# A change to a kernel

A Trainium2 kernel in raw Bass. Each change is traced through the code before it is run; then its result is given, and at the end why.

## The inputs

From the reference program:

~~~python
D_MODEL = 1024
BATCH = 1
SEQ = 1024
DEPTH = 1
DEC_BATCH = 8
DEC_SEQ = 4
PAST_LEN = 512
PAGE_SIZE = 128
SSM_WIDTH = D_MODEL // 2
SSM_GROUP = 16
N_SSM_GROUPS = SSM_WIDTH // SSM_GROUP
SSM_STATE = 64
N_HEADS = 8
HEAD_DIM = 64
ATTN_WIDTH = N_HEADS * HEAD_DIM
N_IDX_HEADS = 8
IDX_DIM = 64
TOPK_MAX = 256
Q_BLOCK = 128
N_BUCKETS = 32
MAX_DISTANCE = 128
D_FF = 4 * D_MODEL
EPS = 1e-6
IN_SPLITS = (SSM_WIDTH, ATTN_WIDTH, ATTN_WIDTH, ATTN_WIDTH, N_IDX_HEADS * IDX_DIM, IDX_DIM, N_IDX_HEADS, D_MODEL, D_MODEL)
D_IN = SSM_WIDTH + 3 * ATTN_WIDTH + N_IDX_HEADS * IDX_DIM + IDX_DIM + N_IDX_HEADS + 2 * D_MODEL
kernel_name = 'hybrid_s5_dsa_gated_decode_step'
~~~

The reference program's inputs, by name, type and shape:

~~~text
x_prompt: float32 [1, 1024, 1024]
x_sample: float32 [8, 4, 1024]
cache_k: float32 [1, 40, 128, 8, 64]
cache_v: float32 [1, 40, 128, 8, 64]
cache_kidx: float32 [1, 40, 128, 64]
state_ssm_re: float32 [1, 8, 32, 64]
state_ssm_im: float32 [1, 8, 32, 64]
page_table: int32 [8, 4]
rel_bias: float32 [32, 8]
norm1_g: float32 [1, 1024]
w_in: float32 [1, 1024, 4680]
q_norm_g: float32 [1, 64]
k_norm_g: float32 [1, 64]
ssm_a_re: float32 [1, 32, 64]
ssm_a_im: float32 [1, 32, 64]
ssm_log_dt: float32 [1, 32]
ssm_b_re: float32 [1, 32, 64, 16]
ssm_b_im: float32 [1, 32, 64, 16]
ssm_c_re: float32 [1, 32, 16, 64]
ssm_c_im: float32 [1, 32, 16, 64]
ssm_d: float32 [1, 512]
w_glu: float32 [1, 512, 512]
w_ssm_out: float32 [1, 512, 1024]
w_attn_out: float32 [1, 512, 1024]
w_o: float32 [1, 1024, 1024]
norm2_g: float32 [1, 1024]
w_up: float32 [1, 1024, 4096]
w_down: float32 [1, 4096, 1024]
~~~

## The kernel

This version passes the check below. Parts that the changes do not touch are left out, as marked.

~~~python
import math
from contextlib import ExitStack
import numpy as np
import concourse.bass as bass
from concourse import mybir
P = 128
D = 1024
KD = D // P
SEQ = 1024
NB, NS = 8, 4
T = SEQ + NB * NS
NT = SEQ // P + 1
H, HD = 8, 64
AW = H * HD
G, GI, SP_ = 32, 16, 64
GP = G // 2
L = 8
NC = SEQ // L
UC = NC + 1 + 2 * NB
YC = NC + 1 + NB
SC = UC + 1
# ... lines 22 to 27 left out
NBUCK = 32
OFF_U, OFF_Q, OFF_K, OFF_V, OFF_QI, OFF_KI, OFF_G = 0, 512, 1024, 1536, 2048, 2560, 2632
TH = T // 3
# ... lines 31 to 52 left out
def tw(i):
    return P if i < NT - 1 else NB * NS
def bucket_rows():
    rows = np.zeros((NBUCK, 3 * P), np.float32)
# ... lines 57 to 66 left out
def hybrid_kernel(nc, a, outs):
    (y_prompt, y_sample, nk_p, nv_p, nki_p, sre_p, sim_p, nk_s, nv_s, nki_s, sre_s, sim_s) = outs
    ctx = ExitStack()
    psum = ctx.enter_context(nc.psum_tensor("psum", [P, 8, 512], F32))
    def sem(name):
        return nc.alloc_semaphore(name=name)
# ... lines 73 to 81 left out
    def view(off, *dims):
        n = int(np.prod(dims))
        assert off + n <= WORDS
        views[0] += 1
        skip = off % 8
        x = nc.alloc_sbuf_tensor_at(f"view{views[0]}_at{off}", [P, skip + n], F32,
                                    offset=ARENA_AT + 4 * (off - skip))
        return shaped(x[:, skip:skip + n], dims)
# ... lines 90 to 107 left out
    gate_dram = scratch("gate_dram", [2 * D // P, P, T])
    ys_dram = scratch("ys_dram", [G, GI, L, YC])
    small_at = [0]
    def small(*dims):
        v = view(small_at[0], *dims)
        small_at[0] += int(np.prod(dims))
        assert small_at[0] <= 2200
        return v
# ... lines 116 to 125 left out
    hT = view(2200, KD, T)
    W = [view(10648, KD, 512), view(14744, KD, 512)]
    Uc = view(18840, G, UC)
    S = view(23480, 2, GP, SC)
# ... lines 130 to 132 left out
    X0 = 40952
    w_in = a["w_in"].rearrange("l (k p) e -> p (l k) e", p=P)
# ... lines 135 to 148 left out
    lv = small(2, 7, GP)
# ... lines 150 to 157 left out
    with nc.Block() as block:
        x_in = [sem("s1_x_in0"), sem("s1_x_in1")]
        par_loaded = sem("s1_par_loaded")
        w_loaded = sem("s1_w_loaded")
# ... lines 162 to 193 left out
        def _(sp):
            def load_x(i):
                src = a["x_prompt"][0, i * P:(i + 1) * P, :] if i < NT - 1 else \
                    a["x_sample"].rearrange("b t d -> (b t) d")
                sp.dma_start(xt[0:tw(i), i % 2, :], src).then_inc(x_in[i % 2], 16)
            load_x(0)
            load_x(1)
            sp.dma_start(par_in[0:GP, 0, :], a["ssm_a_re"].rearrange("l (g h) p -> (l g) (h p)", h=2)).then_inc(par_loaded, 16)
            sp.dma_start(par_in[0:GP, 1, :], a["ssm_a_im"].rearrange("l (g h) p -> (l g) (h p)", h=2)).then_inc(par_loaded, 16)
            sp.dma_start(dt16[0:GP, :], a["ssm_log_dt"].rearrange("l (g h) -> (l g) h", h=2)).then_inc(par_loaded, 16)
# ... lines 204 to 216 left out
            sp.dma_start(W[0], w_in[:, :, OFF_U:OFF_U + 512]).then_inc(w_loaded, 16)
# ... lines 218 to 243 left out
        def _(pool):
# ... lines 245 to 255 left out
            pool.wait_ge(bt_T, 2 * GP // 4)
            pool.memset(M, 0.0).then_inc(m_zero, 1)
        @block.scalar
        def _(act):
# ... lines 260 to 266 left out
            for r in range(2):
                act.wait_ge(c_T, r + 1)
                for m in range(4):
                    for h in range(2):
                        nc.scalar.activation(
                            CTr[64 * h:64 * h + 64, r, 4 * m:4 * m + 4, :],
                            psum[0:64, 2 + r, m * P:(m + 1) * P].rearrange("p (g h o) -> p g h o", h=2, o=GI)[:, :, h, :],
                            ACT.Copy).then_inc(c_ev, 1)
# ... lines 275 to 282 left out
            for m in range(4):
                for part in range(3):
                    act.wait_ge(u_mm, 3 * m + part + 1)
                    bank = psum[:, (3 * m + part) % 4, :]
                    if part < 2:
                        nc.scalar.activation(uTm[:, m, 4 * part:4 * part + 4, 0:NC],
                                             bank.rearrange("p (t c) -> p t c", c=NC), ACT.Copy).then_inc(u_ev, 1)
                    else:
                        smp = bank[:, 0:NB * NS].rearrange("p (t b) -> p t b", b=NB)
                        nc.scalar.activation(uTm[:, m, 0:NS, NC + 1:NC + 1 + NB], smp, ACT.Copy)
                        nc.scalar.activation(uTm[:, m, NS:L, NC + 1 + NB:UC], smp, ACT.Copy).then_inc(u_ev, 1)
            for n in range(2 * GP // 4):
                act.wait_ge(bt_T, n + 1)
                r, g4 = n % 2, n // 2
                nc.scalar.activation(
                    BT[:, 4 * g4:4 * g4 + 4, :, r, :],
                    psum[:, 4 + n % 2, :].rearrange("p (g h s) -> p g h s", h=2, s=SP_), ACT.Copy).then_inc(bt_ev, 1)
        @block.vector
        def _(dve):
            chain = [0]
            def link(ins):
                chain[0] += 1
                ins.then_inc(dve_chain, 1)
                dve.wait_ge(dve_chain, chain[0])
# ... lines 307 to 322 left out
            v.tensor_copy(relbb[0:NBUCK], relb[0:NBUCK].unsqueeze(2).broadcast_to([NBUCK, H, P])).then_inc(relb_done, 1)
            v.tensor_copy(par_in[0:GP, 2, :].rearrange("q (h s) -> q h s", h=2),
                          dt16[0:GP, :].unsqueeze(2).broadcast_to([GP, 2, SP_])).then_inc(par_ready, 1)
# ... lines 326 to 407 left out
            v.tensor_tensor(Kb[0:GI, :, 0:GI], Kb[0:GI, :, 0:GI], dD, ALU.add).then_inc(kern_ev, 1)
        @block.tensor
        def _(pe):
            mm, tr = nc.tensor.matmul, nc.tensor.transpose
# ... lines 412 to 432 left out
            pe.wait_ge(w_loaded, 16)
# ... lines 434 to 457 left out
            for n in range(G // 4):
                if n >= 4:
                    pe.wait_ge(kern_ev, n - 3)
                for q in range(4):
                    g = 8 * (n // 2) + 2 * q + n % 2
                    half = slice(64 * (g % 2), 64 * (g % 2) + 64)
                    for r in range(2):
                        last = mm(psum[0:GI, n % 4, q * P:(q + 1) * P], Bb[half, r, g // 2, :],
                                  Ct[half, r, g // 2, 0:L, :], start=(r == 0), stop=(r == 1))
                last.then_inc(kern_mm, 1)
            for n in range(2 * GP // 4):
# ... lines 469 to 474 left out
    nc.clear_and_free_semaphores([
        *x_in, par_loaded, w_loaded, ident_done, zeroed, sq_done, mean_done, root_done, x_scaled,
        xT_done, hT_done, par_T, c_T, c_ev, dt_done, act_par, par_ready, u_mm, u_ev, u_st, uc_in,
        tabs, kern_mm, kern_ev, kern_st, m_zero, m_in, bt_T, bt_ev, relb_done, bias_mm, bias_ev,
        *bias_st, dve_chain])
    nc.all_engine_barrier()
# ... lines 481 to 487 stand in the diff
    VSETS = [(h, g0, min(3, GP - g0)) for g0 in range(0, GP, 3) for h in range(2)]
    SET_AT = 1
    INIT_AT = SET_AT + len(VSETS)
    nk = (nk_p.rearrange("l b t h d -> (l b t) (h d)"), nk_s.rearrange("l b t h d -> (l b t) (h d)"))
    nv = (nv_p.rearrange("l b t h d -> (l b t) (h d)"), nv_s.rearrange("l b t h d -> (l b t) (h d)"))
# ... lines 493 to 498 stand in the diff
        s_zero = sem("s2_s_zero")
        mm_done = sem("s2_mm")
# ... lines 501 to 503 left out
        bank_free = sem("s2_bank_free")
        nrm_done = sem("s2_nrm")
        T_done = sem("s2_T")
# ... lines 507 to 514 stand in the diff
        init_ev = sem("s2_init_ev")
        dve_chain = sem("s2_dve_chain")
        def k_stores(n, parity):
            return len([m for m in range(NT, min(n, NQK)) if m % 2 == parity])
        @block.sync
        def _(sp):
            sp.dma_start(W[1], w_in[:, :, OFF_Q:OFF_Q + 512]).then_inc(w_in_sem[1], 16)
# ... lines 522 to 527 stand in the diff
                    sp.dma_start(rows(nk, n - NT), nrm[0:tw(n - NT), n % 2, :]).then_inc(k_st[n % 2], 16)
                sp.wait_ge(T_ev, n + 1)
                i = n % NT
                dst = (qT_dram if n < NT else kT_dram).rearrange("m p t -> p m t")
# ... lines 532 to 545 stand in the diff
        @block.scalar
        def _(act):
            def evac_T(n):
# ... lines 549 to 551 left out
                w = tw(n % NT)
                nc.scalar.activation(stT[:, n % 2, :, 0:w],
                                     psum[:, 3 + n % 2, :].rearrange("p (m t) -> p m t", t=P)[:, :, 0:w],
                                     ACT.Copy, scale=HD ** -0.5 if n < NT else 1.0).then_inc(T_ev, 1)
            for n in range(NQK):
                w = tw(n % NT)
                act.wait_ge(mm_done, n + 1)
                nc.scalar.activation(sqb[0:w, :], psum[0:w, n % 3, :], ACT.Square).then_inc(sq_done, 1)
                act.wait_ge(mean_done, n + 1)
                nc.scalar.activation(msq[0:w, :], msq[0:w, :], ACT.Sqrt).then_inc(root_done, 1)
# ... lines 562 to 573 stand in the diff
            chain = [0]
            def link(ins):
                chain[0] += 1
                ins.then_inc(dve_chain, 1)
                dve.wait_ge(dve_chain, chain[0])
            for n in range(NQK):
                w = tw(n % NT)
                ms = msq[0:w, :]
                dve.wait_ge(sq_done, n + 1)
                link(v.tensor_reduce(ms, sqb[0:w, :].rearrange("p (h d) -> p h d", d=HD), AX.X, ALU.add))
                link(v.tensor_scalar(ms, ms, 1.0 / HD, EPS, ALU.mult, ALU.add))
# ... lines 585 to 593 left out
                ins.then_inc(bank_free, 1)
                dve.wait_ge(bank_free, n + 1)
                g = qg if n < NT else kg
                v.tensor_tensor(out, out, g[0:w, :].unsqueeze(1).broadcast_to([w, H, HD]), ALU.mult).then_inc(nrm_done, 1)
                s = n - SET_AT
                if 0 <= s < len(VSETS):
                    half, g0, cnt = VSETS[s]
                    dve.wait_ge(set_mm, s + 1)
                    for r in range(2):
                        ins = v.tensor_copy(S[64 * half:64 * half + 64, r, g0:g0 + cnt, 1:SC],
                                            psum[64 * r:64 * r + 64, 5 + s % 3, 0:cnt * UC].rearrange("p (g c) -> p g c", c=UC))
                    ins.then_inc(set_ev, 1)
                if n == INIT_AT:
                    dve.wait_ge(init_T, 1)
                    dve.wait_ge(set_ev, len(VSETS))
                    for r in range(2):
                        v.tensor_copy(S[:, r, :, NC + 1:NC + 1 + NB].rearrange("p g b -> p b g"),
                                      psum[:, 5, r * P:(r + 1) * P].rearrange("p (b g) -> p b g", g=GP)).then_inc(init_ev, 1)
        @block.tensor
        def _(pe):
            mm, tr = nc.tensor.matmul, nc.tensor.transpose
            def transposes(n):
                w = tw(n % NT)
                pe.wait_ge(nrm_done, n + 1)
                if n >= 2:
                    pe.wait_ge(T_ev, n - 1)
# ... lines 620 to 641 stand in the diff
                    half, g0, cnt = VSETS[s]
                    if s >= 3:
                        pe.wait_ge(set_ev, s - 2)
                    for q in range(cnt):
                        last = mm(psum[:, 5 + s % 3, q * UC:(q + 1) * UC],
# ... lines 647 to 649 left out
                if n == INIT_AT:
                    pe.wait_ge(set_ev, len(VSETS))
                    pe.wait_ge(st_loaded, 32)
# ... lines 653 to 658 stand in the diff
    sc_off = {}
    at = 0
    for i in range(FIRST, NT - 1):
# ... lines 662 to 667 left out
    all_scores = view(SC_AT, SC_WORDS)
    def scores(i):
        return all_scores[0:tw(i), sc_off[i]:sc_off[i] + keys_of(i)]
    kw = view(46876, NT, HD + H)
    R = view(47524, 2, SEQ)
    scan_t = view(49572, 3, 4, NC)
    pg = view(51108, 2, NPG, HD)
    kbT = view(51620, 2, LS)
    Rb = view(52652, LS)
    wsc = small(NT, H)
    qiS = small(NB, H, NS)
    wsel = small(NB, NB * NS)
    Et = small(NS)
    maskS = small(NS)
    wcol = small(NB)
    pt = small(NB * NPG).bitcast(I32)
    finp = small(2, GP)
# ... lines 685 to 695 stand in the diff
        wcol_in = sem("s3_wcol")
        ki_st = sem("s3_ki_st")
        mm_done = sem("s3_mm")
        ev_done = sem("s3_ev")
# ... lines 700 to 704 left out
        relu_done = sem("s3_relu")
# ... lines 706 to 708 left out
        sqk_done = sem("s3_sqk")
        srelu_done = sem("s3_srelu")
        sacc_done = sem("s3_sacc")
# ... lines 712 to 721 stand in the diff
                sp.dma_start(rows(nki, i), kw[0:tw(i), i, 0:HD]).then_inc(ki_st, 16)
            sp.wait_ge(wsc_done, 1)
            sp.dma_start(wi_dram, wsc[0:NB * NS, NT - 1, :]).then_inc(wi_st, 16)
            sp.wait_ge(wi_st, 16)
            with nc.allow_non_contiguous_dma(reason="256 weights, once"):
# ... lines 727 to 733 stand in the diff
                    sp.wait_ge(pT_done, b - 1)
                for j in range(NPG):
                    page = sp.value_load(pt[0:1, b * NPG + j:b * NPG + j + 1], min_val=0, max_val=n_phys - 1)
                    sp.dma_start(pg[:, b % 2, j, :],
# ... lines 738 to 744 stand in the diff
            tt = nc.gpsimd.tensor_tensor
            chain = [0]
            def link(ins):
                chain[0] += 1
                ins.then_inc(scan_chain, 1)
                pool.wait_ge(scan_chain, chain[0])
            start = [S[:, r, :, NC + 1:NC + 1 + NB] for r in range(2)]
            late = [S[:, r, :, NC + 2 + NB:SC] for r in range(2)]
            a4 = [aps4[:, r, :].unsqueeze(2).broadcast_to([P, GP, NB]) for r in range(2)]
            t1, t2 = (scan_t[:, r].rearrange("p q c -> p (q c)")[:, 0:GP * NB].rearrange("p (g b) -> p g b", b=NB)
                      for r in range(2))
            for r, (x, y, op) in enumerate(((start[0], start[1], ALU.subtract), (start[1], start[0], ALU.add))):
                link(tt(t1, a4[0], x, ALU.mult))
# ... lines 758 to 776 stand in the diff
            for n in range(NT + 12):
                act.wait_ge(mm_done, n + 1)
                if n < NT:
                    w = tw(n)
                    nc.scalar.activation(kw[0:w, n, :], psum[0:w, n % 6, 0:HD + H], ACT.Copy).then_inc(ev_done, 1)
                    act.wait_ge(kT_done, n + 1)
                    for half in range(2):
                        ins = nc.scalar.activation(kiT[64 * half:64 * half + 64, n * P:n * P + w],
                                                   psum[0:HD, 6 + n % 2, 0:w], ACT.Copy)
                    ins.then_inc(kT_ev, 1)
                else:
                    m, t3 = divmod(n - NT, 3)
                    nc.scalar.activation(qiT[:, m, TH * t3:TH * (t3 + 1)], psum[:, n % 6, 0:TH], ACT.Copy).then_inc(ev_done, 1)
            act.wait_ge(ev_done, NT + 12)
            for half in range(2):
                nc.scalar.activation(
                    qiS[0:64].rearrange("p b (m h) t -> p h m b t", h=2)[:, half],
                    qiT[64 * half:64 * half + 64, :, SEQ:T].rearrange("p m (b t) -> p m b t", t=NS),
                    ACT.Copy).then_inc(qiS_done, 1)
            for u, (i, h) in enumerate(UNITS):
# ... lines 797 to 800 left out
                nc.scalar.activation(R[:, u % 2, 0:nk_],
                                     psum[:, 2 * (u % 4):2 * (u % 4) + 2, :].rearrange("p a b -> p (a b)")[:, 0:nk_],
                                     ACT.Relu, scale=HD ** -0.5).then_inc(relu_done, 1)
            for b in range(NB):
# ... lines 805 to 808 left out
                nc.scalar.activation(kbT[0:HD, b % 2, PAST:LS], kiT[0:HD, SEQ + NS * b:SEQ + NS * (b + 1)],
                                     ACT.Copy).then_inc(pT_ev, 1)
# ... lines 811 to 814 left out
                nc.scalar.activation(Rb[0:H * NS, :], qk, ACT.Relu, scale=HD ** -0.5).then_inc(srelu_done, 1)
        @block.vector
        def _(dve):
            v = nc.vector
            chain = [0]
            def link(ins):
                chain[0] += 1
                ins.then_inc(dve_chain, 1)
                dve.wait_ge(dve_chain, chain[0])
            rs = NB * NS
            link(v.tensor_reduce(Et[0:rs, :], ident[0:rs, 0:rs].rearrange("p (h t) -> p t h", t=NS), AX.X, ALU.add))
            link(v.tensor_copy(maskS[0:rs, :], Et[0:rs, :]))
            for t in range(NS - 2, -1, -1):
# ... lines 828 to 838 stand in the diff
                s, r, w = scores(i), R[:, u % 2, 0:nk_], wsc[:, i, h:h + 1]
                if h == 0:
                    v.tensor_scalar(s[:, 0:nk_ - P], r[:, 0:nk_ - P], w, None, ALU.mult)
                    v.scalar_tensor_tensor(s[:, nk_ - P:nk_], r[:, nk_ - P:nk_], w, tri, ALU.mult,
                                           ALU.add).then_inc(acc_done, 1)
                else:
                    dve.wait_ge(acc_done, u)
                    v.scalar_tensor_tensor(s, r, w, s, ALU.mult, ALU.add).then_inc(acc_done, 1)
# ... lines 847 to 853 left out
            link(v.tensor_copy(ssc, psum[0:rs, 6:8, :].rearrange("p a b -> p (a b)")[:, 0:LS]))
            link(v.tensor_tensor(ssc[:, PAST:LS], ssc[:, PAST:LS], maskS[0:rs, :], ALU.add))
# ... lines 856 to 862 stand in the diff
                    pe.wait_ge(kT_ev, n - 1)
                w = tw(n)
                tr(psum[0:HD, 6 + n % 2, 0:w], kw[0:w, n, 0:HD], ident[0:w, 0:w]).then_inc(kT_done, 1)
            for n in range(NT + 12):
# ... lines 867 to 877 stand in the diff
                        last = mm(psum[:, n % 6, 0:TH], W[1][:, k, m * P:(m + 1) * P], hT[:, k, TH * t3:TH * (t3 + 1)],
                                  start=(k == 0), stop=(k == KD - 1))
                last.then_inc(mm_done, 1)
                if 1 <= n <= NT:
                    key_T(n - 1)
            pe.wait_ge(ev_done, NT + 12)
            pe.wait_ge(kT_ev, NT)
            for u, (i, h) in enumerate(UNITS):
                if u >= 4:
                    pe.wait_ge(relu_done, u - 3)
                half, nk_ = slice(64 * (h % 2), 64 * (h % 2) + 64), keys_of(i)
                for n0 in range(0, nk_, 512):
                    n1 = min(nk_, n0 + 512)
                    last = mm(psum[:, 2 * (u % 4) + n0 // 512, 0:n1 - n0], qiT[half, h // 2, i * P:(i + 1) * P],
# ... lines 892 to 902 left out
            for b in range(NB):
# ... lines 904 to 906 left out
                for j in range(NPG):
                    last = tr(psum[0:HD, b % 2, j * P:(j + 1) * P], pg[:, b % 2, j, :], ident)
# ... lines 909 to 912 left out
                for n0, n1 in ((0, 512), (512, LS)):
                    last = mm(psum[0:H * NS, 2 + 2 * (b % 2) + n0 // 512, 0:n1 - n0],
                              qiS[0:HD, b].rearrange("p h t -> p (h t)"), kbT[0:HD, b % 2, n0:n1],
                              start=True, stop=True)
                last.then_inc(sqk_done, 1)
# ... lines 918 to 923 stand in the diff
    selt = view(36856 + 2 * SEQ, SEQ)
    masks = view(50600, 2 * (SC_WORDS // 4)).bitcast(BF16)
    NTK = NT - FIRST
    bits = [small(NTK) for _ in range(5)]
    key_b, bit_b, cand_b, inv_b, thr_b = (x.bitcast(I32) for x in bits)
    thr_f = bits[4]
    cnt = small(NTK)
    kvec = small(NTK)
    need = small(NTK)
    NGJ = 48
    def mask_of(i):
        return masks[0:tw(i), sc_off[i]:sc_off[i] + keys_of(i)]
# ... lines 936 to 941 stand in the diff
        so_st = sem("s4_so_st")
        bis = sem("s4_bisect")
# ... lines 944 to 974 stand in the diff
            for r in range(2):
# ... lines 976 to 990 stand in the diff
            v = nc.vector
            chain = [0]
            def link(ins):
                chain[0] += 1
                ins.then_inc(dve_chain, 1)
                dve.wait_ge(dve_chain, chain[0])
# ... lines 997 to 1046 left out
    with nc.Block() as block:
# ... lines 1048 to 1053 left out
        mm_done = sem("s5_mm")
# ... lines 1055 to 1069 left out
        def _(pe):
            mm = nc.tensor.matmul
# ... lines 1072 to 1084 left out
            for n in range(12):
                m, t3 = divmod(n, 3)
# ... lines 1087 to 1091 left out
                last.then_inc(mm_done, 1)
        @block.scalar
        def _(act):
# ... lines 1095 to 1100 left out
            for n in range(12):
                act.wait_ge(mm_done, n + 1)
                if n >= 2:
                    act.wait_ge(glu_done, n - 1)
                nc.scalar.activation(sgl[:, n % 2, :], psum[:, 4 + n % 4, 0:TH], ACT.Sigmoid).then_inc(sig_done, 1)
                m, t3 = divmod(n, 3)
                act.wait_ge(glu_done, n + 1)
                nc.scalar.activation(ysG[0][:, m, TH * t3:TH * (t3 + 1)], glu[:, n % 2, :], ACT.Copy).then_inc(hi_done, 1)
        @block.vector
        def _(dve):
# ... lines 1111 to 1116 left out
            for n in range(12):
                m, t3 = divmod(n, 3)
# ... lines 1119 to 1124 left out
                v.tensor_tensor(ysG[1][:, m, cols], glu[:, n % 2, :], f32(ysG[0][:, m, cols]),
                                ALU.subtract).then_inc(lo_done, 1)
# ... lines 1127 to 1151 left out
    def load_pages(sp, b):
        sp.dma_start(vnew[0:NS, b % 2, :], nv[1][NS * b:NS * (b + 1), :]).then_inc(kv_in[b % 2], 16)
# ... lines 1154 to 1161 left out
    with nc.Block() as block:
# ... lines 1163 to 1177 left out
        def _(sp):
# ... lines 1179 to 1183 left out
            sp.dma_start(vsb, nv[0].rearrange("(j p) e -> p j e", p=P)).then_inc(loaded, 16)
# ... lines 1185 to 1200 left out
        def _(pe):
            mm, tr = nc.tensor.matmul, nc.tensor.transpose
# ... lines 1203 to 1219 left out
            def transposes(u):
                pe.wait_ge(exp_done, u + 1)
                for g in range(first_group[u], first_group[u + 1]):
                    if g >= 2:
                        pe.wait_ge(pT_ev, g - 1)
                    _, b0, cnt_ = groups[g]
                    for b in range(cnt_):
                        last = tr(psum[:, 4 + g % 2, b * P:(b + 1) * P], Pb[:, u % 2, (b0 + b) * P:(b0 + b + 1) * P], ident)
                    last.then_inc(pT_done, 1)
# ... lines 1229 to 1256 left out
        def _(dve):
            v = nc.vector
            def norm(i):
# ... lines 1260 to 1263 left out
                v.tensor_tensor(onorm[:, i % 2].rearrange("p (h d) -> p h d", d=HD),
                                psum[:, 6 + i % 2, :].rearrange("p (h d) -> p h d", d=HD),
                                rsum[:, i, :].unsqueeze(2).broadcast_to([P, H, HD]), ALU.mult).then_inc(o_done, 1)
            def low(i):
                dve.wait_ge(hi_done, i + 1)
                cols = slice(i * P, (i + 1) * P)
                v.tensor_tensor(yaT[1][:, :, cols], psum[:, 6 + i % 2, :].rearrange("p (m t) -> p m t", t=P),
                                f32(yaT[0][:, :, cols]), ALU.subtract).then_inc(lo_done, 1)
            dve.wait_ge(loaded, 16 * (2 * H + 3))
            for u, (i, h) in enumerate(AUNITS):
# ... lines 1274 to 1277 left out
                v.tensor_tensor(x[:, nk_ - near:nk_], x[:, nk_ - near:nk_], Tb[:, h, 2 * P - near:2 * P],
                                ALU.add).then_inc(bias_done, 1)
# ... lines 1280 to 1290 left out
        def _(act):
            def evac(u):
                for g in range(first_group[u], first_group[u + 1]):
# ... lines 1294 to 1297 left out
                    nc.scalar.activation(PTs[:, g % 4].rearrange("p b t -> p (b t)")[:, 0:w], psum[:, 4 + g % 2, 0:w],
                                         ACT.Copy).then_inc(pT_ev, 1)
            def high(i):
                act.wait_ge(oT_done, i + 1)
                nc.scalar.activation(yaT[0][:, :, i * P:(i + 1) * P],
                                     psum[:, 6 + i % 2, :].rearrange("p (m t) -> p m t", t=P), ACT.Copy).then_inc(hi_done, 1)
# ... lines 1304 to 1328 left out
    with nc.Block() as block:
# ... lines 1330 to 1348 left out
        def _(pe):
            mm, tr = nc.tensor.matmul, nc.tensor.transpose
# ... lines 1351 to 1389 left out
        def _(dve):
# ... lines 1391 to 1403 left out
            for b in range(NB):
# ... lines 1405 to 1413 left out
                v.tensor_tensor(x[:, PAST - P:LS], x[:, PAST - P:LS], TbS[0:HR, :], ALU.add).then_inc(bias_done, 1)
# ... lines 1415 to 1421 left out
        def _(act):
            for b in range(NB):
# ... lines 1424 to 1434 left out
                nc.scalar.activation(PTb[0:NS, b % 2, NPG, :], psum[0:NS, 6, NPG * HR:(NPG + 1) * HR],
                                     ACT.Copy).then_inc(pT_ev, 1)
# ... lines 1437 to 1448 left out
    with nc.Block() as block:
        w_loaded = [sem("s8_w0"), sem("s8_w1")]
# ... lines 1451 to 1453 left out
        mm_done = sem("s8_mm")
# ... lines 1455 to 1459 left out
        def _(sp):
            for m in range(KD):
                if m >= 2:
                    sp.wait_ge(w_lo, m - 1)
                for r, name in enumerate(("w_ssm_out", "w_attn_out")):
                    sp.dma_start(wb[:, m % 2, r], a[name].rearrange("l (k p) e -> p (l k) e", p=P)
                                 [:, :, m * P:(m + 1) * P]).then_inc(w_loaded[m % 2], 16)
                if m >= 2:
                    sp.wait_ge(prod_done, 3 * (m - 1))
                for r in range(2):
                    sp.dma_start(gates[:, m % 2, r, :], gate_dram[KD * r + m]).then_inc(g_in[m % 2], 16)
        @block.tensor
        def _(pe):
            for n, (m, t3) in enumerate(MJ):
# ... lines 1474 to 1482 left out
                last.then_inc(mm_done, 1)
        @block.scalar
        def _(act):
            def split_w(m):
                act.wait_ge(w_loaded[m % 2], 32 * (m // 2 + 1))
                if m >= 2:
                    act.wait_ge(mm_done, 3 * (m - 1))
                nc.scalar.activation(wbh[m % 2], wb[:, m % 2], ACT.Copy).then_inc(w_hi, 1)
            split_w(0)
            split_w(1)
            for n, (m, t3) in enumerate(MJ):
                act.wait_ge(mix_done, n + 1)
                nc.scalar.activation(mixT[0][:, m, TH * t3:TH * (t3 + 1)], mix[:, n % 2, :], ACT.Copy).then_inc(hi_done, 1)
# ... lines 1496 to 1498 left out
        def _(pool):
            def split_w(m):
                pool.wait_ge(w_hi, m + 1)
                nc.gpsimd.tensor_tensor(wbl[m % 2], wb[:, m % 2], f32(wbh[m % 2]), ALU.subtract).then_inc(w_lo, 1)
            split_w(0)
            split_w(1)
            for n, (m, t3) in enumerate(MJ):
                cols = slice(TH * t3, TH * (t3 + 1))
                pool.wait_ge(hi_done, n + 1)
                nc.gpsimd.tensor_tensor(mixT[1][:, m, cols], mix[:, n % 2, :], f32(mixT[0][:, m, cols]),
                                        ALU.subtract).then_inc(lo_done, 1)
# ... lines 1510 to 1512 left out
        def _(dve):
            v = nc.vector
            for n, (m, t3) in enumerate(MJ):
                cols = slice(TH * t3, TH * (t3 + 1))
                dve.wait_ge(mm_done, n + 1)
# ... lines 1518 to 1527 left out
                v.tensor_tensor(mix[:, n % 2, :], prod[:, n % 2, 0, :], prod[:, n % 2, 1, :], ALU.add).then_inc(mix_done, 1)
# ... lines 1529 to 1537 left out
    with nc.Block() as block:
        w_loaded = sem("s9_w")
# ... lines 1540 to 1542 left out
        mm_done = sem("s9_mm")
        x1_done = sem("s9_x1")
        @block.sync
        def _(sp):
            def load_w(c):
                if c:
                    sp.wait_ge(w_lo, c)
                sp.dma_start(wo, a["w_o"].rearrange("l (k p) e -> p (l k) e", p=P)[:, :, WQ * c:WQ * (c + 1)]).then_inc(w_loaded, 16)
# ... lines 1551 to 1558 left out
        def _(act):
            for c in range(D // WQ):
                act.wait_ge(w_loaded, 16 * (c + 1))
                if c >= 2:
                    act.wait_ge(mm_done, NT * (c - 1))
                nc.scalar.activation(woh[c % 2], wo, ACT.Copy).then_inc(w_hi, 1)
        @block.gpsimd
        def _(pool):
            for c in range(D // WQ):
                pool.wait_ge(w_hi, c + 1)
                nc.gpsimd.tensor_tensor(wol[c % 2], wo, f32(woh[c % 2]), ALU.subtract).then_inc(w_lo, 1)
        @block.tensor
        def _(pe):
            for n, (c, i) in enumerate(OJ):
# ... lines 1573 to 1580 left out
                last.then_inc(mm_done, 1)
        @block.vector
        def _(dve):
            for n, (c, i) in enumerate(OJ):
                dve.wait_ge(mm_done, n + 1)
                dve.wait_ge(x_in[n % 4], 16 * (n // 4 + 1))
                nc.vector.tensor_tensor(x1[own(i), i, WQ * c:WQ * (c + 1)], psum[own(i), n % 8, 0:WQ], xin[own(i), n % 4, :],
                                        ALU.add).then_inc(x1_done, 1)
# ... lines 1589 to 1602 left out
    with nc.Block() as block:
# ... lines 1604 to 1626 left out
        def _(act):
            def high(n):
                i, k4 = divmod(n, 2)
                act.wait_ge(sc_done, n + 1)
                nc.scalar.activation(h2T[0][:, 4 * k4:4 * k4 + 4, i * P:i * P + tw(i)], scaled[:, n % 2, :, 0:tw(i)],
                                     ACT.Copy).then_inc(hi_done, 1)
# ... lines 1633 to 1644 left out
        def _(pool):
            for n in range(2 * NT):
# ... lines 1647 to 1649 left out
                nc.gpsimd.tensor_tensor(h2T[1][at_], scaled[:, n % 2, :, 0:tw(i)], f32(h2T[0][at_]),
                                        ALU.subtract).then_inc(lo_done, 1)
# ... lines 1652 to 1655 left out
            def link(ins):
                chain[0] += 1
                ins.then_inc(dve_chain, 1)
                dve.wait_ge(dve_chain, chain[0])
# ... lines 1660 to 1688 left out
    with nc.Block() as block:
# ... lines 1690 to 1753 left out
        def _(act):
            def split_high(c, par, old):
# ... lines 1756 to 1758 left out
                nc.scalar.activation(wuh[par], raw_up, ACT.Copy).then_inc(up_hi, 1)
# ... lines 1760 to 1762 left out
                nc.scalar.activation(wdh[par], raw_dn, ACT.Copy).then_inc(dn_hi, 1)
            def square_relu(c, par, old):
                for j, (m, t3) in enumerate(UJ):
# ... lines 1766 to 1773 left out
                    nc.scalar.activation(hid[par][0][:, m, TH * t3:TH * (t3 + 1)], bank, ACT.Copy).then_inc(hi_done, 1)
# ... lines 1775 to 1784 left out
        def _(pool):
            def split_low(c, par):
                pool.wait_ge(up_hi, c + 1)
                nc.gpsimd.tensor_tensor(wul[par], raw_up, f32(wuh[par]), ALU.subtract).then_inc(up_lo, 1)
                pool.wait_ge(dn_hi, c + 1)
                nc.gpsimd.tensor_tensor(wdl[par], raw_dn, f32(wdh[par]), ALU.subtract).then_inc(dn_lo, 1)
# ... lines 1791 to 1794 left out
        def _(dve):
            def low(c, par):
                for j, (m, t3) in enumerate(UJ):
                    cols = slice(TH * t3, TH * (t3 + 1))
                    dve.wait_ge(hi_done, c * NU + (j + 1))
                    nc.vector.tensor_tensor(hid[par][1][:, m, cols], psum[:, (2 * par + j) % UB, 0:TH],
                                            f32(hid[par][0][:, m, cols]), ALU.subtract).then_inc(lo_done, 1)
            def add(c, par, first):
                if not first:
                    dve.wait_ge(add_done, c * ND)
                for j, (i, half) in enumerate(DJ):
                    r, cols = own(i), slice(512 * half, 512 * (half + 1))
                    dve.wait_ge(dn_mm, c * ND + (j + 1))
                    nc.vector.tensor_tensor(x1[r, i, cols], psum[r, 4 + (2 * par + j) % 4, :], x1[r, i, cols],
                                            ALU.add).then_inc(add_done, 1)
# ... lines 1810 to 1840 left out
~~~

## The check

Each version is built for the chip and then run in the instruction-level simulator with its race detector on. The run must end, and the outputs must be finite and agree with the reference within bounds. A version can fail by a data race, a semaphore race, a deadlock, NaN or inf, wrong values, a read of memory that it has not written, or a refusal by the build. The simulator fills memory that was never written with NaN and refuses most reads of bytes that still belong to an earlier tile.

## Change 1, to the kernel above

~~~diff
--- before.py
+++ after.py
@@ -481,7 +481,6 @@
     sqb = view(X0, AW)
     nrm = view(X0 + 512, 2, AW)
     stT = view(X0 + 1536, 2, 4, P)
-    vst = view(X0 + 2560, 2, AW)
     msq = view(X0 + 3584, H)
     st_in = view(X0 + 3600, 2, P)
     NQK = 2 * NT
@@ -493,6 +492,8 @@
     nki = (nki_p.rearrange("l b t d -> (l b t) d"), nki_s.rearrange("l b t d -> (l b t) d"))
     def rows(pair, i):
         return pair[0][i * P:(i + 1) * P, :] if i < NT - 1 else pair[1]
+    Wki = view(47524, KD, HD + H)
+    w_ki_in, w_qi_in = sem("w_ki_in"), sem("w_qi_in")
     with nc.Block() as block:
         w_in_sem = [sem("s2_wk"), sem("s2_wq")]
         st_loaded = sem("s2_st_loaded")
@@ -507,8 +508,6 @@
         T_ev = sem("s2_T_ev")
         T_st = [sem("s2_T_st0"), sem("s2_T_st1")]
         k_st = [sem("s2_k_st0"), sem("s2_k_st1")]
-        v_ev = sem("s2_v_ev")
-        v_st = [sem("s2_v_st0"), sem("s2_v_st1")]
         set_mm = sem("s2_set_mm")
         set_ev = sem("s2_set_ev")
         init_T = sem("s2_init_T")
@@ -522,6 +521,7 @@
             sp.dma_start(W[0], w_in[:, :, OFF_K:OFF_K + 512]).then_inc(w_in_sem[0], 16)
             for r, name in enumerate(("state_ssm_re", "state_ssm_im")):
                 sp.dma_start(st_in[:, r, :], a[name].rearrange("l b (g h) s -> (l b g) (h s)", h=2)).then_inc(st_loaded, 16)
+            sp.dma_start(Wki, w_in[:, :, OFF_KI:OFF_KI + HD + H]).then_inc(w_ki_in, 16)
             for n in range(NQK):
                 if n >= NT:
                     sp.wait_ge(nrm_done, n + 1)
@@ -532,14 +532,10 @@
                 sp.dma_start(dst[:, :, i * P:i * P + tw(i)], stT[:, n % 2, :, 0:tw(i)]).then_inc(T_st[n % 2], 16)
                 if n == NT:
                     sp.wait_ge(mm_done, NT)
-                    sp.dma_start(W[1], w_in[:, :, OFF_V:OFF_V + 512]).then_inc(w_in_sem[1], 16)
-            for n in range(NT):
-                sp.wait_ge(v_ev, n + 1)
-                sp.dma_start(rows(nv, n), vst[0:tw(n), n % 2, :]).then_inc(v_st[n % 2], 16)
+                    sp.dma_start(W[1], w_in[:, :, OFF_QI:OFF_QI + 512]).then_inc(w_qi_in, 16)
             for b in range(2):
                 sp.wait_ge(T_st[b], 16 * NT)
                 sp.wait_ge(k_st[b], 16 * k_stores(NQK, b))
-                sp.wait_ge(v_st[b], 16 * len(range(b, NT, 2)))
         @block.gpsimd
         def _(pool):
             pool.memset(S[:, :, :, 0:1], 0.0).then_inc(s_zero, 1)
@@ -562,12 +558,6 @@
                 if n:
                     evac_T(n - 1)
             evac_T(NQK - 1)
-            for n in range(NT):
-                w = tw(n)
-                act.wait_ge(mm_done, NQK + n + 1)
-                if n >= 2:
-                    act.wait_ge(v_st[n % 2], 16 * (n // 2))
-                nc.scalar.activation(vst[0:w, n % 2, :], psum[0:w, (NQK + n) % 3, :], ACT.Copy).then_inc(v_ev, 1)
         @block.vector
         def _(dve):
             v = nc.vector
@@ -620,22 +610,18 @@
                 for m in range(4):
                     last = tr(psum[:, 3 + n % 2, m * P:m * P + w], nrm[0:w, n % 2, m * P:(m + 1) * P], ident[0:w, 0:w])
                 last.then_inc(T_done, 1)
-            for n in range(3 * NT):
+            for n in range(NQK):
                 i, which = n % NT, n // NT
                 w = tw(i)
                 if i == 0:
-                    pe.wait_ge(w_in_sem[(1, 0, 1)[which]], (16, 16, 32)[which])
-                if 3 <= n < NQK:
+                    pe.wait_ge(w_in_sem[1 - which], 16)
+                if n >= 3:
                     pe.wait_ge(bank_free, n - 2)
-                elif n >= NQK:
-                    pe.wait_ge(bank_free, min(n - 2, NQK))
-                    if n - 3 >= NQK:
-                        pe.wait_ge(v_ev, n - 2 - NQK)
                 for k in range(KD):
-                    last = mm(psum[0:w, n % 3, :], hT[:, k, i * P:i * P + w], W[(1, 0, 1)[which]][:, k, :],
+                    last = mm(psum[0:w, n % 3, :], hT[:, k, i * P:i * P + w], W[1 - which][:, k, :],
                               start=(k == 0), stop=(k == KD - 1))
                 last.then_inc(mm_done, 1)
-                if 1 <= n <= NQK:
+                if n:
                     transposes(n - 1)
                 s = n - SET_AT
                 if 0 <= s < len(VSETS):
@@ -653,6 +639,7 @@
                     for r in range(2):
                         last = tr(psum[:, 5, r * P:(r + 1) * P], st_in[:, r, :], ident)
                     last.then_inc(init_T, 1)
+            transposes(NQK - 1)
     qiT = view(36856, 4, T)
     kiT = view(41080, T)
     SC_AT = 42136
@@ -685,11 +672,25 @@
     ends = small(2, NB, GP)
     n_phys = a["cache_k"].shape[1]
     UNITS = [(i, h) for i in range(FIRST, NT - 1) for h in range(H)]
-    gate_w = [sem("gate_w0"), sem("gate_w1")]
-    def load_gate_w(eng, c):
-        eng.dma_start(W[c % 2], w_in[:, :, OFF_G + 512 * c:OFF_G + 512 * (c + 1)]).then_inc(gate_w[c % 2], 16)
+    vg_w = [sem("vg_w0"), sem("vg_w1")]
+    dve_scan_t = view(SC_AT, 3, 4, NC)
+    def load_vg_w(eng, c):
+        off = OFF_V if c == 0 else OFF_G + 512 * (c - 1)
+        eng.dma_start(W[c % 2], w_in[:, :, off:off + 512]).then_inc(vg_w[c % 2], 16)
+    def scan(tt, link, q, tmp):
+        pair = slice(4 * q, 4 * q + 4)
+        for k in range(7):
+            s = 1 << k
+            w = NC - s
+            lr, li = (lv[:, r, k, pair].unsqueeze(2).broadcast_to([P, 4, w]) for r in range(2))
+            fr, fi = (S[:, r, pair, 1:1 + w] for r in range(2))
+            tr_, ti_ = (S[:, r, pair, 1 + s:1 + NC] for r in range(2))
+            ta, tb, tc = (tmp[:, r, :, 0:w] for r in range(3))
+            for out, x, y, op in ((ta, lr, fr, ALU.mult), (tb, li, fi, ALU.mult), (ta, ta, tb, ALU.subtract),
+                                  (tc, lr, fi, ALU.mult), (tb, li, fr, ALU.mult), (tc, tc, tb, ALU.add),
+                                  (tr_, tr_, ta, ALU.add), (ti_, ti_, tc, ALU.add)):
+                link(tt(out, x, y, op))
     with nc.Block() as block:
-        w_loaded = [sem("s3_w0"), sem("s3_w1")]
         pt_in = sem("s3_pt")
         pg_in = [sem("s3_pg0"), sem("s3_pg1")]
         wi_st = sem("s3_wi_st")
@@ -712,10 +713,10 @@
         sel_done = sem("s3_sel")
         dve_chain = sem("s3_dve_chain")
         scan_chain = sem("s3_scan_chain")
+        dve_scanned = sem("s3_dve_scanned")
         @block.sync
         def _(sp):
-            sp.dma_start(W[0][:, :, 0:HD + H], w_in[:, :, OFF_KI:OFF_KI + HD + H]).then_inc(w_loaded[0], 16)
-            sp.dma_start(W[1], w_in[:, :, OFF_QI:OFF_QI + 512]).then_inc(w_loaded[1], 16)
+            load_vg_w(sp, 0)
             sp.dma_start(pt[0:1, :], a["page_table"].rearrange("(q b) n -> q (b n)", q=1)).then_inc(pt_in, 16)
             for i in range(NT):
                 sp.wait_ge(ev_done, i + 1)
@@ -727,7 +728,6 @@
                 for h in range(H):
                     sp.dma_start(wcol[NS * h:NS * (h + 1), :],
                                  wi_dram.rearrange("(b t) h -> h t b", t=NS)[h]).then_inc(wcol_in, 16)
-            load_gate_w(sp, 0)
             sp.wait_ge(pt_in, 16)
             for b in range(NB):
                 if b >= 2:
@@ -738,7 +738,7 @@
                                  a["cache_kidx"].rearrange("l n r d -> (l n) r d")[bass.ds(page, 1)]
                                  .rearrange("n r d -> (n r) d")).then_inc(pg_in[b % 2], 16)
             sp.wait_ge(ev_done, NT + 12)
-            load_gate_w(sp, 1)
+            load_vg_w(sp, 1)
             sp.wait_ge(ki_st, 16 * NT)
         @block.gpsimd
         def _(pool):
@@ -758,19 +758,9 @@
                 link(tt(t2, a4[1], y, ALU.mult))
                 link(tt(t1, t1, t2, op))
                 link(tt(ends[:, r].rearrange("p b g -> p g b"), t1, late[r], ALU.add))
-            for q in range(GP // 4):
-                pair = slice(4 * q, 4 * q + 4)
-                for k in range(7):
-                    s = 1 << k
-                    w = NC - s
-                    lr, li = (lv[:, r, k, pair].unsqueeze(2).broadcast_to([P, 4, w]) for r in range(2))
-                    fr, fi = (S[:, r, pair, 1:1 + w] for r in range(2))
-                    tr_, ti_ = (S[:, r, pair, 1 + s:1 + NC] for r in range(2))
-                    ta, tb, tc = (scan_t[:, r, :, 0:w] for r in range(3))
-                    for out, x, y, op in ((ta, lr, fr, ALU.mult), (tb, li, fi, ALU.mult), (ta, ta, tb, ALU.subtract),
-                                          (tc, lr, fi, ALU.mult), (tb, li, fr, ALU.mult), (tc, tc, tb, ALU.add),
-                                          (tr_, tr_, ta, ALU.add), (ti_, ti_, tc, ALU.add)):
-                        link(tt(out, x, y, op))
+            for q in range(2):
+                scan(tt, link, q, scan_t)
+            pool.wait_ge(dve_scanned, 1)
             pool.tensor_copy(finp, S[:, :, :, NC])
         @block.scalar
         def _(act):
@@ -828,11 +818,14 @@
                 link(v.tensor_tensor(maskS[0:rs, t:t + 1], maskS[0:rs, t:t + 1], maskS[0:rs, t + 1:t + 2], ALU.add))
             link(v.tensor_scalar(maskS[0:rs, :], maskS[0:rs, :], 1.0, NEG, ALU.subtract, ALU.mult))
             link(v.memset(wsel[0:rs], 0.0))
+            scan(v.tensor_tensor, link, 2, dve_scan_t)
             dve.wait_ge(ev_done, NT)
             v.tensor_scalar(wsc[:, 0:NT - 1, :], kw[:, 0:NT - 1, HD:HD + H], float(np.float32(H ** -0.5)), None, ALU.mult)
             v.tensor_scalar(wsc[0:rs, NT - 1, :], kw[0:rs, NT - 1, HD:HD + H], float(np.float32(H ** -0.5)), None,
                             ALU.mult).then_inc(wsc_done, 1)
             dve.wait_ge(wsc_done, 1)
+            scan(v.tensor_tensor, link, 3, dve_scan_t)
+            v.memset(dve_scan_t[:, 0, 0, 0:1], 0.0).then_inc(dve_scanned, 1)
             for u, (i, h) in enumerate(UNITS):
                 dve.wait_ge(relu_done, u + 1)
                 nk_ = keys_of(i)
@@ -856,7 +849,7 @@
         @block.tensor
         def _(pe):
             mm, tr = nc.tensor.matmul, nc.tensor.transpose
-            pe.wait_ge(w_loaded[0], 16)
+            pe.wait_ge(w_ki_in, 16)
             def key_T(n):
                 pe.wait_ge(ev_done, n + 1)
                 if n >= 2:
@@ -867,11 +860,11 @@
                 if n >= 6:
                     pe.wait_ge(ev_done, n - 5)
                 if n == NT:
-                    pe.wait_ge(w_loaded[1], 16)
+                    pe.wait_ge(w_qi_in, 16)
                 for k in range(KD):
                     if n < NT:
                         w = tw(n)
-                        last = mm(psum[0:w, n % 6, 0:HD + H], hT[:, k, n * P:n * P + w], W[0][:, k, 0:HD + H],
+                        last = mm(psum[0:w, n % 6, 0:HD + H], hT[:, k, n * P:n * P + w], Wki[:, k, :],
                                   start=(k == 0), stop=(k == KD - 1))
                     else:
                         m, t3 = divmod(n - NT, 3)
@@ -918,6 +911,7 @@
             weigh(NB - 1)
     gst = view(47524, 2, TH)
     so = view(46876, 4 * P)
+    vst = view(48232, 2, AW)
     junk = view(36856, 2 * (SC_WORDS // 4)).bitcast(BF16)
     eqt = view(36856, SEQ)
     cum = view(36856 + SEQ, SEQ)
@@ -936,6 +930,7 @@
     with nc.Block() as block:
         mm_done = sem("s4_mm")
         ev_done = sem("s4_ev")
+        v_st = [sem("s4_v_st0"), sem("s4_v_st1")]
         g_st = [sem("s4_g_st0"), sem("s4_g_st1")]
         state_T = sem("s4_state_T")
         so_done = sem("s4_so")
@@ -944,31 +939,42 @@
         dve_chain = sem("s4_dve_chain")
         @block.sync
         def _(sp):
+            for n in range(NT):
+                sp.wait_ge(ev_done, n + 1)
+                sp.dma_start(rows(nv, n), vst[0:tw(n), n % 2, :]).then_inc(v_st[n % 2], 16)
+            load_vg_w(sp, 2)
+            for n in range(NGJ):
+                c, m, t3 = n // 12, n // 3 % 4, n % 3
+                sp.wait_ge(ev_done, NT + n + 1)
+                sp.dma_start(gate_dram[4 * c + m, :, TH * t3:TH * (t3 + 1)], gst[:, n % 2, :]).then_inc(g_st[n % 2], 16)
+                if n % 12 == 11 and c < 2:
+                    load_vg_w(sp, c + 3)
             sp.wait_ge(so_done, 1)
             for r in range(2):
                 sp.dma_start((sre_p, sim_p)[r].rearrange("l b (g h) s -> (l b g) (h s)", h=2),
                              so[0:GP, r * P:(r + 1) * P]).then_inc(so_st, 16)
                 sp.dma_start((sre_s, sim_s)[r].rearrange("l b (g h) s -> (l b g) (h s)", h=2),
                              so[:, (2 + r) * P:(3 + r) * P]).then_inc(so_st, 16)
-            for n in range(NGJ):
-                c, m, t3 = n // 12, n // 3 % 4, n % 3
-                sp.wait_ge(ev_done, n + 1)
-                sp.dma_start(gate_dram[4 * c + m, :, TH * t3:TH * (t3 + 1)], gst[:, n % 2, :]).then_inc(g_st[n % 2], 16)
-                if n % 12 == 11 and c < 2:
-                    load_gate_w(sp, c + 2)
             sp.wait_ge(so_st, 64)
             for b in range(2):
+                sp.wait_ge(v_st[b], 16 * len(range(b, NT, 2)))
                 sp.wait_ge(g_st[b], 8 * NGJ)
         @block.scalar
         def _(act):
+            for n in range(NT):
+                act.wait_ge(mm_done, n + 1)
+                if n >= 2:
+                    act.wait_ge(v_st[n % 2], 16 * (n // 2))
+                w = tw(n)
+                nc.scalar.activation(vst[0:w, n % 2, :], psum[0:w, n % 6, :], ACT.Copy).then_inc(ev_done, 1)
+            for n in range(NGJ):
+                act.wait_ge(mm_done, NT + n + 1)
+                if n >= 2:
+                    act.wait_ge(g_st[n % 2], 16 * (n // 2))
+                nc.scalar.activation(gst[:, n % 2, :], psum[:, (NT + n) % 6, 0:TH], ACT.Sigmoid).then_inc(ev_done, 1)
             act.wait_ge(state_T, 1)
             nc.scalar.activation(so[0:GP, 0:2 * P], psum[0:GP, 6, 0:2 * P], ACT.Copy)
             nc.scalar.activation(so[:, 2 * P:4 * P], psum[:, 6, 2 * P:4 * P], ACT.Copy).then_inc(so_done, 1)
-            for n in range(NGJ):
-                act.wait_ge(mm_done, n + 1)
-                if n >= 2:
-                    act.wait_ge(g_st[n % 2], 16 * (n // 2))
-                nc.scalar.activation(gst[:, n % 2, :], psum[:, n % 6, 0:TH], ACT.Sigmoid).then_inc(ev_done, 1)
         @block.tensor
         def _(pe):
             mm, tr = nc.tensor.matmul, nc.tensor.transpose
@@ -976,15 +982,20 @@
                 tr(psum[0:GP, 6, r * P:(r + 1) * P], finp[:, r, :], ident)
                 last = tr(psum[:, 6, (2 + r) * P:(3 + r) * P], ends[:, r].rearrange("p b g -> p (b g)"), ident)
             last.then_inc(state_T, 1)
-            for n in range(NGJ):
-                c, m, t3 = n // 12, n // 3 % 4, n % 3
-                if n % 12 == 0:
-                    pe.wait_ge(gate_w[c % 2], 16 * (c // 2 + 1))
+            for n in range(NT + NGJ):
+                c = 0 if n < NT else 1 + (n - NT) // 12
+                if n == 0 or (n - NT) % 12 == 0 and n >= NT:
+                    pe.wait_ge(vg_w[c % 2], 16 * (c // 2 + 1))
                 if n >= 6:
                     pe.wait_ge(ev_done, n - 5)
+                m, t3 = (n - NT) // 3 % 4, (n - NT) % 3
                 for k in range(KD):
-                    last = mm(psum[:, n % 6, 0:TH], W[c % 2][:, k, m * P:(m + 1) * P], hT[:, k, TH * t3:TH * (t3 + 1)],
-                              start=(k == 0), stop=(k == KD - 1))
+                    if c == 0:
+                        last = mm(psum[0:tw(n), n % 6, :], hT[:, k, n * P:n * P + tw(n)], W[0][:, k, :],
+                                  start=(k == 0), stop=(k == KD - 1))
+                    else:
+                        last = mm(psum[:, n % 6, 0:TH], W[c % 2][:, k, m * P:(m + 1) * P],
+                                  hT[:, k, TH * t3:TH * (t3 + 1)], start=(k == 0), stop=(k == KD - 1))
                 last.then_inc(mm_done, 1)
         @block.vector
         def _(dve):
~~~

### Trace

1. Hunks in order.
 - Stage 2 views: `vst` leaves X0+2560. `Wki = view(47524, KD, 72)` and sems `w_ki_in`, `w_qi_in` are new; `v_ev`, `v_st` go.
 - Stage 2 SP: loads Wki, loads QI instead of V into W[1], drops the V stores and their waits.
 - Stage 2 ACT: V evacuation removed.
 - Stage 2 PE: loop 27 to 18 trips, `W[1 - which]`, `transposes(NQK - 1)` after the loop.
 - Before stage 3: `vg_w`, `dve_scan_t` at SC_AT, `load_vg_w`, a shared `scan`.
 - Stage 3: loads re-ordered; Pool scans q=0,1 and waits `dve_scanned`; DVE scans q=2,3; PE reads Wki.
 - Stage 4: `vst = view(48232, 2, AW)`, `v_st`; V runs ahead of the gates on SP, ACT and PE; the state stores move to the end.

2. Stage 2 PE. n=0: which=0, W[1], `w_in_sem[1]` 16, which is Q. n=9: W[0], `w_in_sem[0]` 16, which is K. n=3 waits bank_free 1, n=17 waits 15; bank n%3 was last used by n-3, so the count fits. Does the last transpose get lost? The old loop called `transposes(n - 1)` up to n=NQK; now n=17 calls transposes(16) and the line after the loop calls transposes(17). Its waits are nrm_done 18 and T_ev 16. ACT does evac_T(16) within its n=17 trip and evac_T(17) last. INIT_AT is 1+12=13, inside 18 trips. No cycle appears.

3. Stage 2 SP. At n==NT `sp.wait_ge(mm_done, NT)` means all nine Q products from W[1] are complete, so the QI load may overwrite W[1]. Nothing in stage 2 reads W[1] again. The final waits cover T_st and k_st; the V waits leave with the V stores. `w_ki_in` and `w_qi_in` are not waited for here; their only readers are in stage 3, where PE has `pe.wait_ge(w_ki_in, 16)` and, at n==NT, `pe.wait_ge(w_qi_in, 16)`. The semaphores are new and are used once each.

4. Wki bytes. 8*72=576 words, 47524 to 48100. Stage 2 views printed: sqb 40952-41464, nrm to 42488, stT to 43512, msq 44536-44544, st_in 44552-44808. None reaches 47524. Views 130-132 lie unprinted, but they fall between S (ends 23480+4672=28152) and X0=40952. In stage 3, `kw` is 648 words from 46876, ending exactly at 47524. `R = view(47524, 2, SEQ)` does overlap Wki. Can ACT write R while PE still reads Wki? R is first written in the UNITS loop, after ACT has waited mm_done for n=0..20 and then `act.wait_ge(ev_done, NT + 12)`. The Wki products are n<9. That closes it; and until R is written the bytes hold what the Wki load put there.

5. W[0] and W[1] in stage 3. `load_vg_w(sp, 0)` fills W[0] with V at once; K products of stage 2 ended before the block ended, and the key products now use Wki, so nothing reads W[0] in stage 3. `load_vg_w(sp, 1)` waits ev_done NT+12, after all twelve QI products from W[1]. It lands on `vg_w[1]`, first waited for in stage 4.

6. The split scan. Pool pairs 0-7, DVE pairs 8-15 of S, columns 1..128. Pool's `start` uses columns 129..136 and `late` 138..145, so neither touches the scan columns. Temporaries: Pool keeps scan_t at 49572; DVE uses 42136 to 43672. kiT ends at 41080+1056=42136, so ACT's kiT writes stop just short. Stage 2's stT stores from those bytes were waited for. First trip k=0: w=127, reads columns 1..127, writes 2..128. k=6: s=64, w=64, writes 65..128. Every operation goes through `link`, so DVE waits for each result before it is read; the Trainium skill's Vector engine page warns that DRAIN alone does not make a same-engine read after write safe, and link supplies that semaphore. Operands start at partition 0, in SBUF, fp32: legal for a two-input VectorE operation.

7. Does Pool read half-scanned columns for `finp`? The last scan write of q=3 is linked, then the memset increments `dve_scanned`; `pool.wait_ge(dve_scanned, 1)` follows Pool's own linked chain. Both halves are complete. DVE waits for `ev_done` NT between its two scans, and ACT's evacuations do not wait for Pool's scan, so no cycle arises.

8. The memset writes word 42136, and DVE's first score write, unit (FIRST, 0), covers the same word with no wait on the memset. Could the memset land last and put 0 in a score? This is write after write on one VectorE queue. The skill's PSUM page calls this queue strict FIFO, and the Vector page says the next instruction does not start until the eight-stage pipe empties, or starts earlier only when not held. Here both are full-partition writes from one start quadrant. There are also the intervening `relu_done` wait and the ordered write path; the memset's one element is written before a later instruction's first element. No read sits between. Some doubt remains about how the detector counts it. The other temporaries were last read by linked operations.

9. Stage 4 space. gst 47524 to 48228, vst 48232 to 49256, so 46876 to 47388, masks from 50600, scores up to 46876. All disjoint; R is dead after stage 3.

10. Stage 4 counts. V n=0: `vg_w[0]` 16. n=9: c=1, `vg_w[1]` 16. n=21: c=2, `vg_w[0]` 32. n=33: c=3, `vg_w[1]` 32. n=45: c=4, `vg_w[0]` 48. Loads: c=2 after ev_done 9 (V products complete); SP's n=11 waits ev_done 21, then loads 3 into W[1], whose c=1 products are done; n=23 waits 33, then loads 4 into W[0]. Offsets run OFF_G to OFF_G+1536. Each reload of one semaphore follows a wait that PE has already met, so no increment is ambiguous.

11. Banks and staging. PE n≥6 waits ev_done n-5, the evacuation of n-6 in bank n%6. ACT reads bank n%6 for V and (NT+n)%6 for gates, matching PE's index; bank 6 holds only the state transposes. vst: n=2 waits v_st[0] 16, n=8 waits v_st[0] 64, four stores done. Final waits are 80 and 64. gst: n=47 waits g_st[1] 368; final 8*48=384=24*16. The last V tile uses 32 rows in product, copy and store.

12. Does moving the state copy last stall anything? `state_T` is raised by PE before its loop; ACT then copies to so and raises so_done, and SP waits for it after its gate loop. SP's gate loop needs only ev_done. The V stores finish before stage 4 ends, ahead of the printed `nv` reads in later blocks. Semaphore count: two and three added against five removed, no growth.

13. Weighing: the riskiest new access is Wki beneath R, closed by `act.wait_ge(ev_done, NT + 12)`; next is the memset before the scores, ordered by one queue. The W reuse and the counts agree. The forecast is that the check is passed, with slight doubt over step 8 and unprinted lines.

Verdict before the run: it passes the check (chance of passing: 83 in 100).

### Result

The version failed with a data race.

~~~text
RaceCondition: Single-core race (core 0)
WRITE(view49_at42136_1800) without proper synchronization with prior op WRITE(view65_at42136_1816) which is DVE instruction #409, but this WRITE is only synchronized with DVE instructions through #408.
Prior Instruction I-3066 : DVE Memset wait:S[s3_dve_chain]>=119 out=[dt.float32@view65_at42136_1816_set:[[1536, 128], [1, 1]]] mode=Const constant=0  update:S[s3_dve_scanned]++1
Current Instruction I-3068 : DVE TensorScalarPtr wait:S[s3_relu]>=1 out=[dt.float32@view49_at42136_1800_set:[[4740, 128], [1, 256]]] in=[dt.float32@view51_at47524_1802_set+4:[[2052, 128], [1, 256]], dt.float32@view56_at802_1807_set+18:[[74, 128], [1, 1]]] op0=AluOpType.mult reverse0=False op1=AluOpType.bypass reverse1=False apply_transpose=False is_tensor_scalar_addr=False is_scalar_tensor_tensor=False is_tensor_tensor_scan=False negate_second_output=False 
~~~

## Trying a fix

The message names a write after write on DVE. The prior write, I-3066 (DVE #409), is `v.memset(dve_scan_t[:, 0, 0, 0:1], 0.0)`, which waits for s3_dve_chain 119: 7 links of mask setup and 2 * 56 of the scans. It raises only s3_dve_scanned, for which DVE never waits. The current write, I-3068, is the h == 0 `v.tensor_scalar` of the first unit, 256 words from 42136. Its wait, s3_relu >= 1, comes from ACT, so DVE is known complete only through #408. Step 8 saw the overlap but took queue order for completion. The memset line, with `dve_scan_t` placed at SC_AT, set it off. The repair makes DVE wait for the memset before its first score write. Waiting on `dve_scanned` there keeps the scan split and Pool's signal unchanged.

~~~diff
--- before.py
+++ after.py
@@ -827,4 +827,5 @@
             scan(v.tensor_tensor, link, 3, dve_scan_t)
             v.memset(dve_scan_t[:, 0, 0, 0:1], 0.0).then_inc(dve_scanned, 1)
+            dve.wait_ge(dve_scanned, 1)
             for u, (i, h) in enumerate(UNITS):
                 dve.wait_ge(relu_done, u + 1)
~~~

DVE now waits for its own memset before unit 0 writes word 42136, and every earlier scan operation is already linked. The semaphore is raised once, so both waiters read the count 1, and neither lowers it. No cycle arises, since the memset waits only for DVE's chain, and no bytes are added. What remains is a second fault in stage 4, whose counts and spaces agree on the printed lines, or in lines left out. Chance of passing: 88 in 100.

The patched version passed the check.

The run confirms that one wait clears the reported race and that no second fault shows in the simulator; the patched version was not run on a chip. `dve.wait_ge(dve_scanned, 1)` cures the fault, because DVE now waits for the memset itself. What it gives up is any overlap between that one-word memset and the DVE work after it. The split scan, `Wki` and the moved V products all stay, and Pool's wait is unchanged.

## Why change 1 failed

The message shows the rule at work: a wait or an explicit drain, not queue order, orders two overlapping writes of VectorE. Before the change the scan ran on Pool in `scan_t`, and no printed DVE instruction wrote at `SC_AT` earlier in that block.

Neither version was run on a chip, so harm there is not shown. The skill pages give VectorE a strict FIFO queue and measure stale reads after a DRAIN; neither is a wait for a write.

The trace in hindsight. Step 8 met the exact pair, asked the right question and closed it wrongly with "This is write after write on one VectorE queue." The Vector page calls the DRAIN a start-to-start gap and "not a data-visibility fence", and the one start quadrant that step 8 cites points to a second instruction that is not held, which weakens its argument. "The intervening `relu_done` wait" says nothing of the memset, and "written before a later instruction's first element" was asserted.

The printed code showed the convention: `link` waits after every scan step, and `dve.wait_ge(acc_done, u)` orders two score updates of the same engine. The patched version applies it to the memset too.

Step 13 repeats the error of step 8 when it calls the memset before the scores "ordered by one queue". Steps 6 and 7 hold: the scan operations are linked, and Pool's `finp` copy follows both halves.

To carry over. When a change adds a write into scratch that overlaps a later buffer, check that a wait orders the next overlapping write after the completion of that one, even when both are on the same VectorE queue. A semaphore that the earlier write raises for another engine does not order its own engine unless a wait carries that completion back to it.
